# A change to a kernel

A Trainium2 kernel in raw Bass. Each change is traced through the code before it is run; then its result is given, and at the end why.

## The inputs

From the reference program:

~~~python
D_MODEL = 2048
BATCH = 1
SEQ = 256
DEPTH = 1
GRID_W = 64
CTX_LEN = 256
MIX_W = D_MODEL
GDN_W = MIX_W // 2
HYENA_W = MIX_W - GDN_W
GDN_HEADS = 8
GDN_HEAD_DIM = GDN_W // GDN_HEADS
GDN_CONV = 5
GDN_CHUNK = 64
HYENA_CONV = 3
HYENA_EMB = 33
HYENA_FILTER_W = 64
HYENA_DECAY_TARGET = 1e-2
HYENA_FAST_PCT = 0.3
HYENA_SLOW_PCT = 1.5
D_FF = ((8 * D_MODEL // 3 + 255) // 256) * 256
EPS = 1e-6
COL_K = 0
COL_V = COL_K + GDN_W
COL_Q = COL_V + GDN_W
COL_BETA = COL_Q + GDN_W
COL_Z = COL_BETA + 4 * GDN_HEADS
COL_HY = COL_Z + GDN_W
IN_COLS = COL_HY + 3 * HYENA_W
kernel_name = "hybrid_gdn_hyena_prefix_dit_block"
~~~

The reference program's inputs, by name, type and shape:

~~~text
x: float32 [1, 256, 2048]
c: float32 [1, 2048]
ctx: float32 [1, 256, 2048]
c_ctx: float32 [2048]
w_mod: float32 [1, 2048, 12288]
b_mod: float32 [1, 12288]
norm_pre_mix: float32 [1, 2048]
norm_post_mix: float32 [1, 2048]
norm_pre_ffn: float32 [1, 2048]
norm_post_ffn: float32 [1, 2048]
w_in: float32 [1, 2048, 7200]
conv_qkv: float32 [1, 5, 3072]
a_log: float32 [1, 2, 8]
dt_bias: float32 [1, 2, 8]
gdn_norm: float32 [1, 128]
conv_hy: float32 [1, 3, 3072]
conv_hy_b: float32 [1, 3072]
filt_w1: float32 [1, 33, 64]
filt_b1: float32 [1, 64]
filt_freq1: float32 [1, 64]
filt_w2: float32 [1, 64, 64]
filt_b2: float32 [1, 64]
filt_freq2: float32 [1, 64]
filt_w3: float32 [1, 64, 64]
filt_b3: float32 [1, 64]
filt_freq3: float32 [1, 64]
filt_w4: float32 [1, 64, 2048]
hyena_bias: float32 [1, 1024]
w_out: float32 [1, 2048, 2048]
w_gate: float32 [1, 2048, 5632]
w_up: float32 [1, 2048, 5632]
w_down: float32 [1, 5632, 2048]
~~~

## The kernel

This version passes the check below. Parts that the changes do not touch are left out, as marked.

~~~python
from contextlib import ExitStack
import numpy as np
import concourse.bass as bass
from concourse import mybir
F32 = mybir.dt.float32
F32R = mybir.dt.float32r
BF16 = mybir.dt.bfloat16
I32 = mybir.dt.int32
ALU = mybir.AluOpType
ACT = mybir.ActivationFunctionType
P = 128
D = 2048
KT_N = D // P
SEQ = 256
TOK = 512
# ... lines 16 to 31 left out
LEVELS = (1, 2, 4, 8, 16, 32, 64)
RAW_SLOTS, SPLIT_SLOTS = 3, 2
RAW_OF_4 = [0, 1, 2, 1]
class Phase:
    def __init__(self, name, n, iters, raw=None, split=None, joined=False, loads=None):
        self.name, self.n, self.iters, self.joined = name, n, iters, joined
        self.loads = loads or [1] * n
        self.raw = raw or [j % RAW_SLOTS for j in range(n)]
        self.split = split or [j % SPLIT_SLOTS for j in range(n)]
class Stream:
    def __init__(self, phases):
        self.phases, base = {p.name: p for p in phases}, 0
        raw, split = [], []
# ... lines 45 to 51 left out
    def tile(self, p, i, j):
        return p.base + p.n * i + j
# ... lines 54 to 66 left out
    def at(self, t):
        p = next(p for p in reversed(list(self.phases.values())) if t >= p.base)
        return p, (t - p.base) // p.n, (t - p.base) % p.n
# ... lines 70 to 84 left out
        before = sum(1 for t in range(p.base) if self.raw[t] == s)
# ... lines 86 to 90 left out
def host_constants():
# ... lines 92 to 96 left out
    blocks = np.stack([np.where((i // s) % 2 == 0, i >= j, i <= j) for s in LEVELS[1:]])
# ... lines 98 to 103 left out
    C, S = np.cos(t * w), np.sin(t * w)
# ... lines 105 to 118 left out
def build(nc, A, out):
    ctx = ExitStack()
    with ctx:
        base0 = (nc.sbuf_base + 63) // 64 * 64
        KB = 1024
        def at(name, kb, shape, dt=F32):
            return nc.alloc_sbuf_tensor_at(name, shape, dt, offset=base0 + int(kb * KB))
        def sem(name):
            return ctx.enter_context(nc.semaphore(name))
        hh = at("h_hi", 0, [P, KT_N, TOK], F32R)
        hl = at("h_lo", 32, [P, KT_N, TOK], F32R)
# ... lines 130 to 140 left out
        modc = at("mod", 128, [P, 2, 96])
        bmod = at("bmod", 128.75, [P, 96])
# ... lines 143 to 168 left out
        bA, bM, bY, bDT, bD, bBeta = (at(n, G0_ + 1 + 2 * q, [P, NCHUNK, P])
                                      for q, n in enumerate(("A", "M", "YT", "DT", "D", "beta_rows")))
# ... lines 171 to 181 left out
        rqe = at("q_scales", 205.3125, [P, 4])
        ssb = at("sumsq_o", 205.375, [P, 4, 2])
        xc = at("xc", 156, [P, KT_N, TOK])
        xsq = [at(f"x_sq{u}", kb, [P, 4, TOK]) for u, kb in enumerate((188, 148))]
        rr = at("rms", 192, [P, 3, TOK])
# ... lines 187 to 192 stand in the diff
        macc_h = at("w_mod_sum_h", 80, [P, 512])
        mpiece_h = [at(f"w_mod_piece_h{s}", 82 + 2 * s, [P, 512]) for s in range(3)]
        macc_o = at("w_mod_sum_o", 148, [P, 4, 512])
        mtile_o = [at(f"w_mod_tile_o{s}", 188 + 8 * s, [P, TILE]) for s in range(2)]
        macc_d = at("w_mod_sum_d", 22, [P, 512])
        mpiece_d = [at(f"w_mod_piece_d{s}", 24 + 2 * s, [P, 512]) for s in range(4)]
        gb = at("gate_rows", 158.0625, [P, 2, TOK])
# ... lines 200 to 209 left out
        kri = at("k_re_im", 32, [P, KT_N, TOK])[:, :, SEQ:]
# ... lines 211 to 231 left out
        dn = at("down_out", 0, [P, 2, D])
        dsq = at("down_sq", 16, [P, 2, 512])
        r3 = at("rms3", 21, [P, 4, 2])
        dss = at("down_sumsq", 21.0625, [P, 4, 2])
        rdiag = at("rms_diagonal", 20, [P, 2, P])
# ... lines 237 to 243 stand in the diff
        W0, W = Phase("out0", 2, 1), Phase("out", 14, 1)
        Fa0 = Phase("ffa0", 4, 1, [2, 0, 1, 2], [0, 2, 1, 0])
# ... lines 246 to 257 stand in the diff
               "ffa0": in_order("w_ff_t", Fa0, 0), "ffa": in_order("w_ff_t", Fa, 4),
               "ffb": in_order("w_ff_t", Fb, 24)}
        DNK = 11
        kri_d = nc.dram_tensor("k_re_im_spilled", (P, KT_N, SEQ), F32, kind="Internal").ap()
        landed = [sem(f"raw_landed{s}") for s in range(RAW_SLOTS)]
        hi_ready, lo_ready, w_used = sem("w_hi_ready"), sem("w_lo_ready"), sem("w_tile_used")
        head_consts_in = sem("head_consts_in")
        c_in, consts_in, res_in, stored = sem("c_in"), sem("consts_in"), sem("res_in"), sem("stored")
        x_in = [sem(f"x_in{j}") for j in range(4)]
        cs_ready, cs_act, xsq_done, xsum_done, xn_done = sem("c_ready"), sem("c_act"), sem("x_squared"), sem("x_summed"), sem("x_normed")
        xsq_used, xsum_rows = sem("x_sq_used"), sem("x_sum_rows")
        mod_landed = [sem(f"mod_landed{s}") for s in range(len(mraw))]
        lev_in, rates_in, rates_pe, win_ready = sem("lev_in"), sem("window_rates_in"), sem("window_rates_spread"), sem("window_ready")
        mod_used, rows_out, rows_t, mod_cols = sem("mod_tile_used"), sem("mod_rows_out"), sem("mod_rows_t"), sem("mod_cols")
        mpiece_landed, mtile_landed, dpiece_landed = ([sem(f"mod_{n}_landed{s}") for s in range(c)]
                                                      for n, c in (("head", 3), ("out", 2), ("down", 4)))
        first_landed, first_used = [sem(f"mod_first_landed{j}") for j in range(4)], sem("mod_first_used")
# ... lines 275 to 280 stand in the diff
        beta_rows, att_done = sem("beta_rows"), sem("attention_done")
        scan_pe, scan_act, scan_dve = ([sem(f"scan_{n}_{m}") for m in "fb"] for n in ("pe", "act", "dve"))
        o_pe, o_act, o_dve = sem("o_pe"), sem("o_act"), sem("o_dve")
        filt_in, filt_in2, fl_pe, fl_act, fl_dve = (sem("filter_mlp_in"), sem("filter_in"), sem("filter_pe"), sem("filter_act"),
                                                    sem("filter_dve"))
        filt_zero = sem("filter_first_back_tap_zero")
        filt_pad, filt_in_w = sem("filter_rows_padded"), sem("filter_inner_weights_in")
        kri_out, kri_in, dft_in = sem("k_re_im_stored"), sem("k_re_im_back"), sem("dft_back")
        hy_u, hy_p, hy_b, hy_y = sem("hyena_transformed"), sem("hyena_products"), sem("hyena_back"), sem("hyena_out")
        y_hi, y_lo, mix_hi, mix_lo = sem("hyena_hi"), sem("hyena_lo"), sem("mix_hi_ready"), sem("mix_lo_ready")
        wo_free, wo_sq, wo_sum, post1 = sem("out_bank_free"), sem("out_sq"), sem("out_sq_used"), sem("res_done")
        r_ln, r_exp, r_done, h2_s = sem("rms2_log_ready"), sem("rms2_first_ready"), sem("rms2_ready"), sem("h2_scaled")
        s2_sq, s2_sum, h2_f, h2_hi, h2_lo = sem("res_sq"), sem("res_sq_used"), sem("h2_f32"), sem("h2_hi"), sem("h2_lo")
        ff_half, ff_gate = sem("ff_half_out"), sem("ff_gate_summed")
        ff_silu, ff_act, ff_hi, ff_lo = sem("ff_silu"), sem("ff_act"), sem("ff_hi"), sem("ff_lo")
        dn_free, dn_sq, dn_y, dn_r = sem("down_banks_free"), sem("down_sq"), sem("down_last_out"), sem("down_rms_ready")
        dn_t, fin = sem("down_turned"), sem("result_ready")
        LV = range(1, 7)
        STEPS = {"ip": ["tok", "dec", "dT", "kT", "qT", "kk", "u"] + [x for l in LV for x in (f"DN{l}", f"Y{l}", f"UT{l}") if x != "DN1"],
                 "ia": ["lf0", "lf1", "vt", "sq", "e1", "e2", "qn", "kT", "qT", "qe"] + [x for l in LV for x in (f"X{l}", f"Y{l}") if x != "X1"],
                 "iv": ["hv", "nr", "kt", "A", "U0", "D1", "ag"] + [x for l in LV for x in (f"M{l}", f"DT{l}", f"D{l}") if x != "D1"] + ["Z"],
                 "sp": ["z0", "s0", "k1", "z1", "s1", "k2", "z2", "s2", "k3", "z3"],
# ... lines 303 to 318 left out
        def w_sp(e, d, h, name):
            wait_step(e, scan_pe[d], "sp", h, name)
# ... lines 321 to 324 left out
        def w_op(e, h, name):
            wait_step(e, o_pe, "op", h, name)
        def w_ov(e, h, name):
            wait_step(e, o_dve, "ov", h, name)
# ... lines 329 to 335 stand in the diff
        def piece_landed(pairs, u, k):
            s = piece_slot(u, k)
            return 16 * (PAIR_USES[s] * pairs + sum(piece_slot(0, q) == s for q in range(16)) * u
                         + sum(piece_slot(u, q) == s for q in range(k + 1)))
# ... lines 340 to 345 left out
        def bc(a, n=P):
            return a.unsqueeze(2).broadcast_to([a.shape[0], a.shape[1], n])
        def mid(a, m=NCHUNK):
            return a.unsqueeze(1).broadcast_to([a.shape[0], m, a.shape[1]])
        IDN, TRI, ONES = sq[:, 0], (sq[:, 1], sq[:, 2]), sq[:, 3]
        hvv = [t[:].rearrange("p (t c d) -> p t c d", t=7, c=NCHUNK) for t in hv]
        BETA, HALF_BETA, EG, NEG_BETA_EG, E_REM, E_LAST, BETA_GAP = range(7)
        X, Y, Z, F, OO = G[0], G[1], G[2], (G[3], G[4]), G[5]
# ... lines 354 to 374 left out
        def split_hi(e, p, i, j):
            e.wait_ge(landed[p.raw[j]], st.landed(p, i, j))
            e.copy(whi[p.split[j]][:], raw[p.raw[j]][:]).then_inc(hi_ready, 1)
        def split_lo(e, p, i, j):
            e.wait_ge(hi_ready, st.tile(p, i, j) + 1)
            e.tensor_tensor(wlo[p.split[j]][:], raw[p.raw[j]][:], whi[p.split[j]][:].bitcast(F32),
                            ALU.subtract).then_inc(lo_ready, 1)
        def refill(e, split, p, i, j):
            e.wait_ge(w_used, st.tile(p, i, j) + 1)
            for u in st.refill(p, i, j):
                split(e, *u)
        def tile_done(e, p, i, j):
            e.wait_ge(w_used, st.tile(p, i, j) + 1)
        def upper_ready(e, p, i, j):
            e.wait_ge(hi_ready, st.tile(p, i, j) + 1)
        def lower_ready(e, p, i, j):
            e.wait_ge(lo_ready, st.tile(p, i, j) + 1)
        def tile_ready(e, p, i, j):
            upper_ready(e, p, i, j)
            lower_ready(e, p, i, j)
        def mm3(e, o, s, kk, xh, xl, first, last):
            a, b = whi[s][:, kk * P:(kk + 1) * P], wlo[s][:, kk * P:(kk + 1) * P]
            e.matmul(o, a, xh, start=first, stop=False)
            e.matmul(o, a, xl, start=False, stop=False)
            return e.matmul(o, b, xh, start=False, stop=last)
# ... lines 400 to 531 left out
        def uh_pe(pe, h, taps):
            pe.wait_ge(taps_done, taps)
            for t in range(2):
                last = pe.transpose(OO[:, at_chunk(2 + t)], cx1[:, at_chunk(t)], IDN)
# ... lines 536 to 538 left out
        def head_piece(pe, p, i, j, kind, k0, k1):
            n, b = TOK if kind in "kv" else SEQ, O[p.split[j] % 2]
            if k0 == 0:
                wait_count(pe, evac, tile_number(p, i, j) - 1)
            if p is H0 and kind in "kv":
# ... lines 544 to 549 stand in the diff
            if k1 == KT_N:
                last.then_inc(w_used, 1)
        def filter_mlp_pe(pe, l):
            if l:
                pe.wait_ge(fl_act, l)
# ... lines 555 to 604 left out
        def first_out_piece(pe, j, q):
            s = W0.split[j]
            if q == 0:
                tile_ready(pe, W0, 0, j)
                pe.wait_ge(evac, tile_number(W0, 0, j) - 1)
# ... lines 610 to 616 left out
            if q == 3:
                last.then_inc(w_used, 1)
# ... lines 619 to 657 left out
        def tail_pe(pe):
# ... lines 659 to 678 left out
            uh(); pr(0); scan("z0"); pr(1); scan("s0"); inv("tok"); scan("k1"); pr(2); scan("z1"); inv("dec"); scan("s1")
# ... lines 680 to 684 left out
            scan2("k1"); hu(2); scan2("z1"); pr(25); scan2("s1"); pr(26); hb(0); pr(27); scan2("k2"); pr(28); hu(3); pr(29)
# ... lines 686 to 689 left out
        def _(pe):
            def chunk(m, *between):
                for j in range(4):
                    t = 4 * m + j
                    s = MOD_SLOT[t]
                    pe.wait_ge(mod_landed[s], 16 * MOD_SLOT[:t + 1].count(s))
                    if j == 0 and m >= 2:
                        pe.wait_ge(rows_out, m - 1)
                    if t == 28:
                        pe.wait_ge(fl_act, 11)
                    for kk in range(4):
                        last = pe.matmul(mod_bank(m)[32 * kk:32 * kk + 32, :], cpad[:, 4 * j + kk],
                                         mraw[s][:, kk * 512:(kk + 1) * 512], start=(j == 0), stop=(j == 3))
                    last.then_inc(mod_used, 1)
                    if j == 0 and m:
                        rows_to_columns(m - 1)
                    if j < len(between):
                        between[j]()
            def rows_to_columns(m):
                pe.wait_ge(rows_out, m + 1)
# ... lines 710 to 724 stand in the diff
                    last = pe.matmul(G[0][32 * kk:32 * kk + 32, :], ONES[:, 0:32], xsq[j % 2][:, kk], start=(j == 0), stop=(j == 3))
                last.then_inc(xsq_used, 1)
            def squares_sum():
                pe.wait_ge(xsum_rows, 1)
                pe.matmul(G[2][:, :], ONES, rr[:, 2], start=True, stop=True).then_inc(xsum_done, 1)
# ... lines 730 to 750 left out
            def spectra(n0, n1):
                for n in range(n0, n1):
                    spectrum(n)
            def k_part(k0, k1):
                head_piece(pe, H0, 0, 0, "k", k0, k1)
            def v_part(k0, k1):
                head_piece(pe, H0, 0, 1, "v", k0, k1)
            def q_part(k0, k1):
                head_piece(pe, H0, 0, 2, "q", k0, k1)
# ... lines 760 to 762 left out
            mlp(1)
            pe.wait_ge(cs_ready, 1)
            chunk(0, lambda: (squares(0), squares(1), mlp(2)), lambda: (squares(2), spin(2), taps_(0, 3)),
                  lambda: (squares(3), squares_sum(), taps_(3, 8)))
# ... lines 767 to 781 stand in the diff
            first_chunk(1)
            gates_pe(pe, 3)
            q_part(4, 8)
            first_chunk(2)
# ... lines 786 to 788 left out
            head_pe(pe, Hf, 0, 0, 0, 0)
            for i in range(H.iters):
                head_pe(pe, H, i, 0, 2 * i + 1, 1)
                head_pe(pe, H, i, 6, 2 * i + 2, 0)
            tail_pe(pe)
            def out_tile(j):
                pe.wait_ge(wo_free, j + 3)
                mm_term(pe, O[j % 2][:, :SEQ], W, 0, j, lambda k: mh[:, k], lambda k: ml[:, k], 0, 3 * KT_N).then_inc(w_used, 1)
# ... lines 797 to 800 left out
            def keep_warm(n):
                for _ in range(n):
                    pe.matmul(G[5][:, 0:P], ONES, IDN, start=True, stop=True)
            sum_squares(0, 0, True)
            for j in range(W.n):
# ... lines 806 to 823 left out
            def ff_tiles(p, i, m0, j0=0):
                for j in range(j0, 4):
                    b = (O[0], O[1], G[2], G[3])[j]
                    pe.wait_ge(hi_ready, st.tile(p, i, j) + 1)
# ... lines 828 to 830 left out
                    pe.wait_ge(lo_ready, st.tile(p, i, j) + 1)
                    for k in range(KT_N):
                        last = mm_lower(pe, b, p.split[j], k, h2h[:, k], k == KT_N - 1)
                    last.then_inc(w_used, 1)
            tile_ready(pe, Fa0, 0, 1)
            pe.wait_ge(ff_act, 1)
            for k in range(KT_N):
                pe.wait_ge(h2_lo, k + 1)
                for j in range(2):
                    last = mm_pair(pe, O[j], Fa0.split[j], k, h2[:, k], h2h[:, k], k == 0, k == KT_N - 1)
                    if k == KT_N - 1:
                        last.then_inc(w_used, 1)
# ... lines 843 to 847 left out
            for i in range(DN.iters):
                for j in range(DN.n):
# ... lines 850 to 864 left out
                    last.then_inc(w_used, 1)
# ... lines 866 to 926 left out
        def scan_act_(act, h, u, step):
# ... lines 928 to 934 left out
            for d in BOTH:
# ... lines 936 to 939 left out
                if n >= 2:
                    act.copy(vt[d][:, 1], F[d][:, at_chunk(0)]).then_inc(scan_act[d], 1)
        def uh_act(act, h):
            act.wait_ge(uh_t, h + 1)
            act.copy(utok[:, :, bass.ds(h * P, P)], OO[:, 2 * P:4 * P].rearrange("p (t n) -> p t n", t=2)).then_inc(uh_out, 1)
# ... lines 945 to 947 left out
        def filter_evac(act, q):
            part, f, n = q // 4, (q // 2) % 2, q % 2
            act.wait_ge(fl_pe, 12 + q)
            act.copy(kri_f[part][:, f, 2 * n:2 * n + 2], G[3 + q % 3][:, :].rearrange("p (c n) -> p c n", c=2)).then_inc(fl_act, 1)
        @block.scalar
        def _(act):
            act.dma_start(fw[0:EMB, 0:FW], A["filt_w1"]).then_inc(filt_in, 16)
            act.dma_start(fm[0:EMB, 3], A["c_pos"]).then_inc(filt_in, 16)
            act.dma_start(fv[:], A["filt_v"]).then_inc(filt_in, 16)
            act.dma_start(wrates[:], A["c_rates"]).then_inc(rates_in, 16)
            act.dma_start(fw[0:FW, 3 * FW:3 * FW + 2 * HY_CH], A["filt_w4"]).then_inc(filt_in2, 16)
            act.wait_ge(c_in, 32)
            act.activation(cvec[:, 1], cvec[:, 0], ACT.Tanh, scale=0.5).then_inc(cs_act, 1)
            act.dma_start(hb0[:], A["hyena_bias"]).then_inc(filt_in2, 16)
            act.dma_start(dft_f[:], A["c_dft"][:, 0:2]).then_inc(filt_in2, 16)
# ... lines 963 to 967 left out
            def rows_evac(m):
# ... lines 969 to 971 left out
                act.copy(rows[:], mod_bank(m)[:, :]).then_inc(rows_out, 1)
            def h_part(i):
                act.wait_ge(scal_ready, i + 1)
                for k in range(4 * i, 4 * i + 4):
                    act.activation(xc[:, k, 0:SEQ], xc[:, k, 0:SEQ], ACT.Identity, bias=modc[:, 0, k:k + 1],
                                   scale=scal[:, 0, 0, k:k + 1])
                act.drain()
                for k in range(4 * i, 4 * i + 4):
                    act.wait_ge(hx_ready, k + 1)
                    act.copy(hh[:, k], xc[:, k]).then_inc(h_hi, 1)
            def squares(j):
# ... lines 983 to 985 left out
                act.activation(xsq[j % 2][:], xc[:, 4 * j:4 * j + 4], ACT.Square).then_inc(xsq_done, 1)
# ... lines 987 to 993 left out
            act.wait_ge(xsq_used, 4)
            act.activation(rr[:, 2], G[0][:, :], ACT.Copy, scale=1.0 / 32).then_inc(xsum_rows, 1)
            rows_evac(0)
            rows_evac(1)
# ... lines 998 to 1004 stand in the diff
            filter_evac(act, 4)
            rows_evac(3)
            filter_evac(act, 5)
            act.wait_ge(mod_used, 16)
            split_hi(act, H0, 0, 0)
# ... lines 1010 to 1013 left out
            rows_evac(5)
            act.wait_ge(mod_used, 22)
            split_hi(act, H0, 0, 1)
            h_part(2)
# ... lines 1018 to 1024 stand in the diff
            act.activation(gb[32:48, 0], G[2][32:48, :TOK], ACT.Identity, bias=small[32:48, 1:2])
            act.activation(small[32:48, 4:5], small[32:48, 0:1], ACT.Exp)
            act.drain()
            act.activation(gb[32:48, 1], gb[32:48, 0], ACT.Abs)
# ... lines 1029 to 1032 left out
            def evac_qkv(p, i, j, h, t, middle):
                tile_done(act, p, i, j)
# ... lines 1035 to 1039 left out
                o, s = O[p.split[j] % 2], 1 if t == 2 else 2
                view = o[:, :s * SEQ].rearrange("p (s n) -> p s n", s=s)
                act.copy(pre[:, 0:s, 2:2 + SEQ], view)
                act.activation(silu[t][:], view, ACT.Copy, scale=middle).then_inc(evac, 1)
            def evac_z(p, i, j, h):
                tile_done(act, p, i, j)
                wait_count(act, zs_done, h)
                act.copy(zbuf[:], O[p.split[j]][:, :SEQ]).then_inc(evac, 1)
# ... lines 1048 to 1051 left out
            def evac_hy(p, i, j, taps_before, dst, middle, bias):
                tile_done(act, p, i, j)
                act.wait_ge(taps_done, taps_before)
                o = O[p.split[j]][:, :SEQ]
                act.copy(pre[:, 0, 2:2 + SEQ], o)
# ... lines 1057 to 1067 left out
            def first_act():
                act.wait_ge(w_used, st.tile(H0, 0, 0) + 1)
# ... lines 1070 to 1081 left out
                act.copy(rows[:], G[5][:, :]).then_inc(rows_out, 1)
            def head_act(p, i, j0, g, u):
                def re(t):
                    refill(act, split_hi, p, i, j0 + t)
                def rp():
                    if not (isinstance(g, int) and g == 0):
                        act.wait_ge(w_used, st.tile(p, i, j0))
# ... lines 1089 to 1121 left out
            def tail_act():
# ... lines 1123 to 1150 left out
                def mh_(h0, h1):
                    w_ov(act, h1 - 1, "mix")
                    tile_done(act, HT, 0, HT.n - 1)
                    act.copy(mh[:, h0:h1], mixf[:, h0:h1]).then_inc(mix_hi, 1)
                def yh(c):
                    tile_done(act, HT, 0, HT.n - 1)
                    act.wait_ge(hy_y, c + 1)
                    act.copy(mh[:, 8 + 2 * c:10 + 2 * c], x0[:, 2 * c:2 * c + 2]).then_inc(y_hi, 1)
                act.wait_ge(w_used, st.tile(HT, 0, 0))
# ... lines 1160 to 1182 left out
            def root_guess(summed, sums):
                act.wait_ge(summed, KT_N)
                act.activation(r2[:, 0], sums[:, :SEQ], ACT.Ln, bias=small[:, 9:10], scale=1.0 / D).then_inc(r_ln, 1)
# ... lines 1186 to 1200 left out
            def res_squares(k0, k1):
                act.wait_ge(post1, k1)
                if k1 > 8:
                    act.wait_ge(s2_sum, k1 - 8)
                act.activation(xsq2[:, k0 % 8:(k1 - 1) % 8 + 1], xres[:, k0:k1], ACT.Square).then_inc(s2_sq, 1)
# ... lines 1206 to 1227 left out
            for k in range(KT_N):
                act.wait_ge(h2_f, k + 1)
                act.activation(h2h[:, k], h2f[:, k], ACT.Identity, bias=modc[:, 0, 48 + k:49 + k]).then_inc(h2_hi, 1)
            act.activation(fs[:, 0, 0:1], ONES[:, 0:1], ACT.Silu)
            def ff_act_(p, i, m0):
                for u in range(2):
# ... lines 1234 to 1236 left out
                    act.copy(gs[:, u], gate[:, SEQ:]).then_inc(ff_half, 1)
# ... lines 1238 to 1241 left out
                    act.copy(uh[:, u], up[:, SEQ:]).then_inc(ff_half, 1)
                    refill(act, split_hi, p, i, 2 * u + 1)
                    act.wait_ge(ff_act, m + 3)
                    act.copy(fhi[:, bass.ds(m, 1), :], fa[:, u:u + 1]).then_inc(ff_hi, 1)
# ... lines 1246 to 1264 left out
        mulv, addv, subv = ALU.mult, ALU.add, ALU.subtract
# ... lines 1266 to 1367 left out
        def scan_dve_(v, h, u, step):
# ... lines 1369 to 1377 left out
            if step == "mix":
                w_op(v, h, "tr")
                v.wait_ge(zs_done, h + 1)
                v.scalar_tensor_tensor(out=mixf[:, bass.ds(h, 1), :], in0=F[0][:, 0:SEQ].unsqueeze(1), scalar=small[:, 3:4],
                                       in1=zs[:].unsqueeze(1), op0=mulv, op1=mulv).then_inc(o_dve, 1)
# ... lines 1383 to 1397 left out
            for d in BOTH:
# ... lines 1399 to 1407 left out
                else:
                    w_sp(v, d, h, f"k{n}")
                    last = v.scalar_tensor_tensor(out=vt[d][:, 0], in0=F[d][:, at_chunk(1)],
                                                  scalar=hvv[u][:, NEG_BETA_EG, c, d:d + 1], in1=vt[d][:, 0], op0=mulv, op1=addv)
                last.then_inc(scan_dve[d], 1)
        def filter_mlp_dve(v, l):
            v.wait_ge(fl_pe, l + 1)
            v.tensor_scalar(fm[0:FW, 1], G[3][0:FW, 0:SEQ], fv[:, 2 * l:2 * l + 1], fv[:, 2 * l + 1:2 * l + 2], addv, mulv)
            v.drain()
            v.tensor_scalar(fm[0:FW, 2], fm[0:FW, 1], 1 / (2 * np.pi), 12582912.0, mulv, addv)
            v.drain()
            v.tensor_scalar(fm[0:FW, 2], fm[0:FW, 2], 12582912.0, None, subv)
            for c in TWO_PI:
                v.drain()
                v.scalar_tensor_tensor(out=fm[0:FW, 1], in0=fm[0:FW, 2], scalar=-c, in1=fm[0:FW, 1], op0=mulv, op1=addv)
# ... lines 1423 to 1431 left out
        def filter_sums_dve(v):
            v.drain()
            v.tensor_tensor(filt[0:1, 0, 0:HY_CH], filt[0:1, 0, 0:HY_CH], hb0[:], addv)
            v.wait_ge(filt_zero, 1)
            v.drain()
            for t in range(2):
                v.tensor_tensor(ab[:, 0, t], filt[:, t, 0:HY_CH], filt[:, t, HY_CH:], addv)
# ... lines 1439 to 1441 left out
        def _(v):
# ... lines 1443 to 1445 left out
            v.scalar_tensor_tensor(out=cvec[:, 2], in0=cvec[:, 1], scalar=1.0, in1=cvec[:, 0], op0=addv, op1=mulv)
            v.tensor_tensor(sel[:], IDN[:, 0:2], IDN[:, 32:34], addv)
            v.tensor_tensor(strict[:, 0], TRI[1], IDN, subv)
            v.tensor_tensor(strict[:, 1], TRI[0], IDN, subv)
            v.tensor_copy(trir[:], sq[:, 1:3])
# ... lines 1451 to 1464 stand in the diff
                    last = v.scalar_tensor_tensor(out=scal[:, s_, 0, 4 * i:4 * i + 4], in0=modc[:, s_, 16 + 4 * i:20 + 4 * i],
                                                  scalar=1.0, in1=vec[:, 0, 4 * i:4 * i + 4], op0=addv, op1=mulv)
                last.then_inc(scal_ready, 1)
                v.drain()
                for k in range(4 * i, 4 * i + 4):
                    v.tensor_scalar(xc[:, k, SEQ:TOK], xc[:, k, SEQ:TOK], scal[:, 1, 0, k:k + 1], modc[:, 1, k:k + 1],
                                    mulv, addv).then_inc(hx_ready, 1)
            def h_rest(i):
                for k in range(4 * i, 4 * i + 4):
                    v.wait_ge(h_hi, k + 1)
                    v.tensor_tensor(hl[:, k], xc[:, k], hh[:, k].bitcast(F32), subv).then_inc(h_lo, 1)
# ... lines 1476 to 1483 left out
            v.tensor_scalar(rr[:, 1], G[2][:, :], 1.0 / D, EPS, mulv, addv)
            v.drain()
            newton(v, rr[:, 0], rr[:, 1], rr[:, 2])
            mod_columns(1)
            def x_normed(k0, k1):
                for k in range(k0, k1):
                    last = v.tensor_tensor(xc[:, k], xc[:, k], rr[:, 0], mulv)
                return last
# ... lines 1492 to 1498 stand in the diff
            mod_columns(3)
            h_scales(1)
            split_lo(v, H0, 0, 0)
            h_rest(1)
# ... lines 1503 to 1505 left out
            split_lo(v, H0, 0, 1)
# ... lines 1507 to 1516 left out
            v.tensor_scalar(gb[0:16, 0], gb[0:16, 0], 0.5, 0.5, mulv, addv)
            v.scalar_tensor_tensor(out=gb[32:48, 1], in0=gb[32:48, 0], scalar=0.0, in1=gb[32:48, 1], op0=ALU.max, op1=addv)
# ... lines 1519 to 1534 left out
            def conv_silu(h, t):
                v.wait_ge(tanh_st, 3 * h + (t + 1))
                n = silu[t].shape[1]
                v.scalar_tensor_tensor(out=silu[t][:], in0=th[:, 0:n], scalar=1.0, in1=silu[t][:],
                                       op0=addv, op1=mulv).then_inc(silu_done, 1)
            def z_silu(h):
                v.wait_ge(z_tanh, h + 1)
                v.scalar_tensor_tensor(out=zs[:], in0=zs[:], scalar=1.0, in1=zbuf[:], op0=addv, op1=mulv).then_inc(zs_done, 1)
# ... lines 1543 to 1581 left out
            def head_dve(p, i, j0, g, u):
                def re(t):
                    refill(v, split_lo, p, i, j0 + t)
                def rp():
                    if not (isinstance(g, int) and g == 0):
                        v.wait_ge(w_used, st.tile(p, i, j0))
# ... lines 1588 to 1627 left out
            def tail_dve():
# ... lines 1629 to 1671 left out
                v.wait_ge(w_used, st.tile(HT, 0, 0))
# ... lines 1673 to 1696 left out
            def split_half(s):
                p, i, j = third_ff
                v.wait_ge(hi_ready, st.tile(p, i, j) + 1)
# ... lines 1700 to 1722 left out
            for k in range(KT_N):
                v.scalar_tensor_tensor(out=xres[:, k], in0=ot[:, k], scalar=scal2[:, 0, k:k + 1], in1=xres[:, k],
                                       op0=mulv, op1=addv).then_inc(post1, 1)
# ... lines 1726 to 1728 left out
            def h2_rms(k0, k1):
                v.wait_ge(h2_s, k0 // 4 + 1)
                v.tensor_tensor(h2f[:, k0:k1], h2f[:, k0:k1], mid(r2[:, 0], k1 - k0), mulv).then_inc(h2_f, k1 - k0)
            def h2_rest(k0, k1):
                for k in range(k0, k1):
                    v.wait_ge(h2_hi, k + 1)
                    v.scalar_tensor_tensor(out=h2l[:, k], in0=h2f[:, k], scalar=modc[:, 0, 48 + k:49 + k],
                                           in1=h2h[:, k].bitcast(F32), op0=addv, op1=subv).then_inc(h2_lo, 1)
# ... lines 1737 to 1744 left out
            split_half(1).then_inc(lo_ready, 1)
            h2_rest(10, 16)
            v.drain()
            def ff_dve(p, i, m0, lo, l0):
                for u in range(2):
# ... lines 1750 to 1752 left out
                    v.tensor_tensor(gs[:, u], gate[:, :SEQ], gs[:, u], addv).then_inc(ff_gate, 1)
# ... lines 1754 to 1769 left out
            for i in range(DN.iters):
                for j in range(DN.n):
# ... lines 1772 to 1778 left out
                    if n == 3 and q == DN_TILES - 2:
# ... lines 1780 to 1785 left out
                        v.tensor_scalar(r3[:, 3], r3[:, 0], 1.0 / D, EPS, mulv, addv)
# ... lines 1787 to 1790 left out
            v.scalar_tensor_tensor(out=r3[:, 1], in0=dss[:, 3], scalar=1.0 / D, in1=r3[:, 3], op0=mulv, op1=addv)
            v.drain()
            newton(v, r3[:, 0], r3[:, 1], r3[:, 2])
            for t in range(2):
                v.tensor_scalar(rdiag[:, t], IDN, r3[:, 0, t:t + 1], None, mulv).then_inc(dn_r, 1)
            for m, b in enumerate(TURN_BANKS):
                v.wait_ge(dn_t, m + 1)
                for k in (2 * m, 2 * m + 1):
                    v.scalar_tensor_tensor(out=res[:, k], in0=b[:, (k % 2) * SEQ:(k % 2 + 1) * SEQ], scalar=scal2[:, 2, k:k + 1],
                                           in1=xres[:, k], op0=mulv, op1=addv).then_inc(fin, 1)
        @block.gpsimd
        def _(g):
            def piece(n, k):
                return A["w_mod_t"][4 * n + k // 4][:, k % 4 * 512:(k % 4 + 1) * 512]
# ... lines 1805 to 1811 left out
            g.dma_start(fw[0:FW, FW:2 * FW], A["filt_w2"]).then_inc(filt_in_w, 16)
            g.dma_start(fw[0:FW, 2 * FW:3 * FW], A["filt_w3"]).then_inc(filt_in_w, 16)
            g.dma_start(vec[:], A["norms_t"]).then_inc(consts_in, 16)
            g.dma_start(bmod[:], A["b_mod_t"]).then_inc(consts_in, 16)
# ... lines 1816 to 1818 left out
            g.dma_start(small[32:48, 0:1], A["a_log_t"]).then_inc(head_consts_in, 16)
            g.dma_start(small[32:48, 1:2], A["dt_bias_t"]).then_inc(head_consts_in, 16)
            g.dma_start(taps[:], A["conv_qkv_t"]).then_inc(head_consts_in, 16)
            g.dma_start(hytaps[:], A["conv_hy_t"]).then_inc(head_consts_in, 16)
            g.dma_start(hybias[:], A["conv_hy_b_t"]).then_inc(head_consts_in, 16)
# ... lines 1824 to 1832 stand in the diff
            g.wait_ge(first_used, 4)
            g.wait_ge(w_used, st.tile(H0, 0, 1) + 1)
            head_load(0, 0)
            with g.Fori(0, H.iters) as i:
# ... lines 1837 to 1839 left out
            by_pairs = A["w_mod_t"].rearrange("(c g) p (h f) -> g h p c f", g=4, h=2)
# ... lines 1841 to 1846 left out
            tile_done(g, Fb, Fb.iters - 1, Fb.n - 1)
# ... lines 1848 to 1852 left out
        def _(sp):
            def load(p, i, j):
                n = st.free(st.raw, p, i, j)
                if n is not None:
                    sp.wait_ge(lo_ready, n)
                if p is DN:
                    n, q = DN_GROUP(i, j)
                    rows_ = A["w_down_t"].rearrange("(g n b) p f -> g p n b f", n=4, b=4)[n]
                    to = raw[p.raw[j]][:].rearrange("p (n k f) -> p n k f", n=4, k=4)
                    k0 = 4 * q
                    while k0 < 4 * q + 4:
                        k1 = min(4 * q + 4, k0 // DNK * DNK + DNK)
                        sp.dma_start(to[:, :, k0 - 4 * q:k1 - 4 * q],
                                     rows_[:, :, k0 // DNK, k0 % DNK * P:(k0 % DNK + k1 - k0) * P].rearrange("p n (k f) -> p n k f", f=P))\
                            .then_inc(landed[p.raw[j]], 16)
                        k0 = k1
                    return
                    return
                a, first, step = src[p.name]
                sp.dma_start(raw[p.raw[j]][:], a[step * i + first[j]]).then_inc(landed[p.raw[j]], 16)
            def stream(p):
                if p.iters <= 2:
                    for i in range(p.iters):
                        for j in range(p.n):
                            if p is HT and j == 4:
                                sp.wait_ge(macc_used, HEADS - 1)
                                sp.dma_start(dft[:], A["c_dft"]).then_inc(dft_in, 16)
                                tile_done(sp, H, 2, 7)
                                sp.wait_ge(kri_out, 32)
                                sp.dma_start(kri, kri_d).then_inc(kri_in, 16)
                            if p is W and j == 2:
                                sp.wait_ge(hy_b, 4)
                            if p is Fa0 and j == 2:
                                tile_done(sp, HT, 0, HT.n - 1)
                                sp.wait_ge(hy_p, 8)
                                sp.dma_start(xres[:], A["xres_t"]).then_inc(res_in, 16)
                            load(p, i, j)
                else:
                    with sp.Fori(0, p.iters) as i:
                        for j in range(p.n):
                            load(p, i, j)
            def mod_load(t):
                s = MOD_SLOT[t]
                before = [u for u in range(t) if MOD_SLOT[u] == s]
                if before:
                    sp.wait_ge(mod_used, before[-1] + 1)
                if t == 13:
                    sp.wait_ge(xsq_used, 4)
                elif t == 21:
                    sp.wait_ge(xn_done, 1)
# ... lines 1903 to 1909 stand in the diff
            sp.wait_ge(c_in, 32)
            sp.wait_ge(filt_in, 16 * 3)
            def x_load(j):
                sp.dma_start(xc[:, 4 * j:4 * j + 4], A["xc_t"][:, 4 * j:4 * j + 4]).then_inc(x_in[j], 16)
            x_load(0)
            x_load(1)
            for t in range(32):
                mod_load(t)
# ... lines 1918 to 1926 stand in the diff
                    load(H0, 0, 1)
            sp.wait_ge(mod_used, 31)
            load(H0, 0, 2)
            sp.wait_ge(fl_act, 11)
            for part in range(2):
                sp.dma_start(kri_d[:, 8 * part:8 * part + 8], kri_f[part][:].rearrange("p f c n -> p (f c) n")).then_inc(kri_out, 16)
            for p in (Hf, H, HT, W0):
                stream(p)
            stream(W)
            j = W.n - 1
            sp.wait_ge(landed[W.raw[j]], st.landed(W, 0, j))
            for p in (Fa0, Fa, Fb, DN):
                stream(p)
            for m in range(KT_N):
                sp.wait_ge(fin, m + 1)
                sp.dma_start(out[m], res[:, m]).then_inc(stored, 16)
            sp.wait_ge(stored, 16 * KT_N)
def layouts(inputs):
    f = lambda n: np.ascontiguousarray(inputs[n], dtype=np.float32)
    c = np.ascontiguousarray
    a = {}
    kp = lambda w: w.reshape(w.shape[0] // P, P, w.shape[1])
    cols = lambda vct: c(vct.reshape(-1, P).T)
    def blocks(w):
        k, n = w.shape
        return c(w.reshape(k // P, P, n // P, P).transpose(2, 1, 0, 3).reshape(n // P, P, k))
    wm = f("w_mod")[0]
    a["w_mod_t"] = c(wm.reshape(4, 4, P, 24, 512).transpose(3, 0, 2, 1, 4).reshape(96, P, TILE))
    wi = f("w_in")[0]
    W1 = 1024
    k_, v_, q_ = wi[:, 0:W1], wi[:, W1:2 * W1], wi[:, 2 * W1:3 * W1]
# ... lines 1958 to 1966 stand in the diff
    a["w_ff_t"] = c(np.stack([blocks(f("w_gate")[0]), blocks(f("w_up")[0])], 1).reshape(88, P, TILE))
    wd = f("w_down")[0]
    a["w_down_t"] = c(wd.reshape(4, 11, P, 16, P).transpose(3, 0, 2, 1, 4).reshape(64, P, 11 * P))
    x, ctx_ = f("x")[0], f("ctx")[0]
    xt, ct_ = kp(c(x.T)), kp(c(ctx_.T))
    a["xc_t"] = c(np.concatenate([xt, ct_], -1).transpose(1, 0, 2))
    a["xres_t"] = c(xt.transpose(1, 0, 2))
    a["c_t"] = c(np.stack([cols(f("c")[0]), cols(f("c_ctx"))], -1).reshape(P, 2 * KT_N))
    a["norms_t"] = c(np.stack([cols(f(n)[0]) for n in ("norm_pre_mix", "norm_post_mix", "norm_pre_ffn", "norm_post_ffn")], 1))
    a["b_mod_t"] = cols(f("b_mod")[0])
    cq = f("conv_qkv")[0].reshape(KW, 3, HEADS, P)
    a["conv_qkv_t"] = c(cq.transpose(3, 2, 1, 0).reshape(P, HEADS, 15))
    chy = f("conv_hy")[0].reshape(HW_, 3, HEADS, P)[:, [1, 2, 0]]
    a["conv_hy_t"] = c(chy.transpose(3, 2, 1, 0).reshape(P, HEADS, 9))
    a["conv_hy_b_t"] = c(f("conv_hy_b")[0].reshape(3, HEADS, P)[[1, 2, 0]].transpose(2, 1, 0))
    a["a_log_t"] = c(f("a_log")[0].reshape(16, 1))
    a["dt_bias_t"] = c(f("dt_bias")[0].reshape(16, 1))
    a["gdn_norm_t"] = c(f("gdn_norm")[0].reshape(P, 1))
    for n in ("filt_w1", "filt_w2", "filt_w3", "filt_w4"):
        a[n] = f(n)[0]
    a["filt_v"] = c(np.stack([f(n)[0] for n in ("filt_b1", "filt_freq1", "filt_b2", "filt_freq2", "filt_b3", "filt_freq3")]
# ... lines 1988 to 1991 left out
def kernel(**inputs):
# ... lines 1993 to 2002 left out
    return np.ascontiguousarray(o.transpose(2, 0, 1).reshape(1, SEQ, D))
~~~

## The check

Each version is built for the chip and then run in the instruction-level simulator with its race detector on. The run must end, and the outputs must be finite and agree with the reference within bounds. A version can fail by a data race, a semaphore race, a deadlock, NaN or inf, wrong values, a read of memory that it has not written, or a refusal by the build. The simulator fills memory that was never written with NaN and refuses most reads of bytes that still belong to an earlier tile.

## Change 1, to the kernel above

~~~diff
--- before.py
+++ after.py
@@ -187,6 +187,8 @@
         rows = at("mod_rows", 198, [P, TOK])
         cpad = at("c_padded", 201.0625, [P, KT_N, 32])
         sel = at("row_select", 203.0625, [P, 2])
+        gw = at("w_gates", 120, [P, KT_N, 32])
+        gsel = at("gate_select", 200, [P, 2, 2, 16])
         mraw = [at(f"w_mod_raw{s}", kb, [P, TILE]) for s, kb in enumerate((88, 104, 96, 112, 64, 72, 140, 188, 24, 148))]
         mraw_h = [at(f"w_mod_raw_h{j}", kb, [P, TILE]) for j, kb in enumerate((164, 172, 180, 148))]
         MOD_SLOT = [0, 1, 2, 3, 4, 5, 6, 0, 1, 2, 3, 4, 5, 9, 6, 0, 4, 5, 6, 4, 5, 7, 8, 6, 4, 8, 6, 4, 8, 5, 4, 6]
@@ -237,7 +239,6 @@
         res = at("result", 48, [P, KT_N, SEQ])
         G = [ctx.enter_context(nc.psum_tensor(f"g{i}", [P, 512], F32)) for i in range(6)]
         O = [ctx.enter_context(nc.psum_tensor(f"o{i}", [P, 512], F32)) for i in range(2)]
-        GA = Phase("gates", 1, 1, [2], [1])
         H0, Hf = Phase("head0", 3, 1, [2, 1, 0], [0, 3, 0]), Phase("heads_first", 6, 1, [1, 0] * 3, [1, 0] * 3)
         H = Phase("heads", 12, 3, [1, 0] * 6, [1, 0] * 6, joined=True)
         HT = Phase("heads_tail", 11, 1, [1, 0] * 5 + [1], [1, 0] * 5 + [1])
@@ -246,12 +247,12 @@
         Fa, Fb = Phase("ffa", 4, 5, RAW_OF_4, [1, 0] * 2), Phase("ffb", 4, 16, RAW_OF_4, [1, 0] * 2)
         DN_TILES = FF_T // 4
         DN = Phase("down", 44, 1, split=[1, 0] * 22, loads=[2 if q in (2, 5, 8) else 1 for q in range(DN_TILES)] * 4)
-        st = Stream([GA, H0, Hf, H, HT, W0, W, Fa0, Fa, Fb, DN])
+        st = Stream([H0, Hf, H, HT, W0, W, Fa0, Fa, Fb, DN])
         st.plan()
         N_CONST, N_HEAD_CONST = 2, 6
         in_order = lambda a, p, first: (A[a], [first + j for j in range(p.n)], p.n)
         of_heads = lambda h: [7 * (h + 1) + j for j in range(3)] + [7 * h + j for j in range(3, 6)]
-        src = {"gates": in_order("w_gates_t", GA, 0), "head0": in_order("w_heads_t", H0, 0),
+        src = {"head0": in_order("w_heads_t", H0, 0),
                "heads_first": (A["w_heads_t"], of_heads(0), 0), "heads": (A["w_heads_t"], of_heads(1) + of_heads(2), 14),
                "heads_tail": (A["w_heads_t"], [7 * HEADS - 4, 7 * HEADS - 3, 7 * HEADS - 2] + [7 * h + 6 for h in range(HEADS)], 0),
                "out0": in_order("w_out_t", W0, 0), "out": in_order("w_out_t", W, 2),
@@ -275,6 +276,7 @@
         mtile_done, macc_used = sem("mod_late_piece_done"), sem("mod_sum_used")
         scal_ready, hx_ready, h_hi, h_lo = sem("scales_ready"), sem("h_ctx_scaled"), sem("h_hi_ready"), sem("h_lo_ready")
         gates_act, gates_dve, gates_t = sem("gates_act"), sem("gates_dve"), sem("gates_pe")
+        gw_in, gparts, gparts_out, gsum = sem("gate_weights_in"), sem("gate_parts"), sem("gate_parts_out"), sem("gates_summed")
         evac, taps_done, tanh_st, silu_done = sem("head_tile_out"), sem("conv_taps_done"), sem("conv_tanh"), sem("silu_done")
         z_tanh, zs_done, uh_t, uh_out = sem("z_tanh"), sem("z_silu_done"), sem("uh_transposed"), sem("uh_out")
         inv_pe, inv_act, inv_dve = sem("inverse_pe"), sem("inverse_act"), sem("inverse_dve")
@@ -329,7 +331,7 @@
         HEAD_TILES, TAIL_TILES = "kvqzxh", "zxh" + "y" * HEADS
         FIRST_OUT = (0, 1, 2, 3, 4, 5, 6, 8, 9, 10, 11, 12, 13, 14, 15, 7)
         def tile_number(p, i, j):
-            return st.tile(p, i, j) - 1
+            return st.tile(p, i, j)
         PAIR_USES, HEAD_PIECES = (11, 11, 10), 16 * (HEADS - 1)
         def piece_slot(u, k):
             return (k + u) % 3
@@ -544,6 +546,7 @@
                 if k0 == 0:
                     tile_ready(pe, p, i, j)
                 for k in range(k0, k1):
+                    pe.wait_ge(h_lo, k + 1)
                     last = mm3(pe, b[:, :n], p.split[j], k, hh[:, k, :n], hl[:, k, :n], k == 0, k == KT_N - 1)
             else:
                 last = mm_term(pe, b[:, :n], p, i, j, lambda k: hh[:, k, :n], lambda k: hl[:, k, :n], 3 * k0, 3 * k1)
@@ -710,15 +713,18 @@
                 if m:
                     pe.wait_ge(mod_cols, m)
                 for b in range(4):
-                    last = pe.matmul(G[1][:, b * 2:(b + 1) * 2], rows[:, b * P:(b + 1) * P], sel[:], start=True, stop=True)
+                    last = pe.transpose(G[1][:, b * P:(b + 1) * P], rows[:, b * P:(b + 1) * P], IDN)
                 last.then_inc(rows_t, 1)
-            def gates_part(k0, k1):
-                if k0 == 0:
-                    tile_ready(pe, GA, 0, 0)
-                for k in range(k0, k1):
-                    pe.wait_ge(h_lo, k + 1)
-                    last = mm3(pe, G[2][:, :TOK], GA.split[0], k, hh[:, k, :], hl[:, k, :], k == 0, k == KT_N - 1)
-                return last
+            def gates_part(i):
+                if i == 0:
+                    pe.wait_ge(gw_in, 16)
+                pe.wait_ge(h_hi, 4 * i + 4)
+                for g in range(4):
+                    last = pe.matmul(G[2][32 * g:32 * g + 32, :], gw[:, 4 * i + g], xc[:, 4 * i + g], start=(i == 0), stop=(i == 3))
+                last.then_inc(gparts, 1)
+            def gates_sum():
+                pe.wait_ge(gparts_out, 1)
+                pe.matmul(G[2][0:64, :], gsel[:].rearrange("p a q r -> p (a q r)"), rr[:, 2], start=True, stop=True).then_inc(gsum, 1)
             def squares(j):
                 pe.wait_ge(xsq_done, j + 1)
                 for kk in range(4):
@@ -767,15 +773,16 @@
             chunk(1)
             chunk(2, lambda: spectra(0, 2), lambda: spectra(2, 3), lambda: spectra(3, 5), lambda: spectra(5, 7))
             chunk(3, lambda: spectra(7, 8), lambda: spectra(8, 10), lambda: spectra(10, 11), lambda: spectra(11, 13))
-            chunk(4, lambda: spectra(13, 15), lambda: spectra(15, 16), lambda: gates_part(0, 2), lambda: gates_part(2, 4))
-            chunk(5, lambda: k_part(0, 2), lambda: k_part(2, 4), lambda: gates_part(4, 6), lambda: gates_part(6, 8))
-            chunk(6, lambda: k_part(4, 6), lambda: k_part(6, 8), lambda: gates_part(8, 10), lambda: gates_part(10, 12))
-            chunk(7, lambda: k_part(8, 10), lambda: k_part(10, 12), lambda: v_part(0, 2))
+            chunk(4, lambda: spectra(13, 15), lambda: spectra(15, 16), lambda: gates_part(0))
+            chunk(5, lambda: k_part(0, 2), lambda: k_part(2, 4), lambda: gates_part(1))
+            chunk(6, lambda: k_part(4, 6), lambda: k_part(6, 8), lambda: v_part(0, 2), lambda: gates_part(2))
+            chunk(7, lambda: k_part(8, 10), lambda: k_part(10, 12), lambda: v_part(2, 4))
             rows_to_columns(7)
-            v_part(2, 8)
-            gates_part(12, KT_N).then_inc(w_used, 1)
+            v_part(4, 12)
+            gates_part(3)
             k_part(12, KT_N)
-            v_part(8, KT_N)
+            gates_sum()
+            v_part(12, KT_N)
             first_chunk(0)
             gates_pe(pe, 1)
             q_part(0, 4)
@@ -998,7 +1005,6 @@
             filter_evac(act, 0)
             filter_evac(act, 1)
             rows_evac(2)
-            split_hi(act, GA, 0, 0)
             filter_evac(act, 2)
             h_part(0)
             filter_evac(act, 3)
@@ -1018,7 +1024,9 @@
             rows_evac(6)
             rows_evac(7)
             h_part(3)
-            tile_done(act, GA, 0, 0)
+            act.wait_ge(gparts, 4)
+            act.copy(rr[:, 2], G[2][:, :]).then_inc(gparts_out, 1)
+            act.wait_ge(gsum, 1)
             act.wait_ge(gates_dve, 1)
             act.wait_ge(head_consts_in, 16 * N_HEAD_CONST)
             act.activation(gb[0:16, 0], G[2][0:16, :TOK], ACT.Tanh, scale=0.5)
@@ -1451,14 +1459,19 @@
             v.drain()
             v.tensor_scalar(cvec[:, 2], cvec[:, 2], 0.5, None, mulv)
             v.tensor_tensor(sel[:], sel[:], IDN[:, 64:66], addv)
+            v.memset(gsel[:], 0.0)
             v.drain()
+            v.tensor_reduce(gsel[:, :, 0], IDN.rearrange("p (g a r) -> p a r g", g=4, a=2), mybir.AxisListType.X, addv)
             v.tensor_tensor(sel[:], sel[:], IDN[:, 96:98], addv)
             v.tensor_copy(cpad[:, :, 0:2], cvec[:, 2].rearrange("p (k q) -> p k q", q=2)).then_inc(cs_ready, 1)
             def mod_columns(m):
                 c0 = 4 * (m // 2) + 16 * (m % 2)
                 v.wait_ge(rows_t, m + 1)
-                v.tensor_tensor(modc[:, :, c0:c0 + 4], G[1][:, 0:8].rearrange("p (b q) -> p q b", q=2),
-                                bmod[:, c0:c0 + 4].unsqueeze(1).broadcast_to([P, 2, 4]), addv).then_inc(mod_cols, 1)
+                v.tensor_reduce(modc[:, :, c0:c0 + 4], G[1][:, :].rearrange("p (b g r) -> p r b g", b=4, g=4)[:, 0:2],
+                                mybir.AxisListType.X, addv).then_inc(mod_cols, 1)
+                v.drain()
+                v.tensor_tensor(modc[:, :, c0:c0 + 4], modc[:, :, c0:c0 + 4],
+                                bmod[:, c0:c0 + 4].unsqueeze(1).broadcast_to([P, 2, 4]), addv)
             def h_scales(i):
                 v.drain()
                 for s_ in range(2):
@@ -1492,7 +1505,6 @@
             x_normed(0, 4)
             h_scales(0)
             x_normed(4, 8)
-            split_lo(v, GA, 0, 0)
             mod_columns(2)
             h_rest(0)
             x_normed(8, KT_N).then_inc(xn_done, 1)
@@ -1824,9 +1836,10 @@
             g.dma_start(small[:, 2:3], A["gdn_norm_t"]).then_inc(head_consts_in, 16)
             g.wait_ge(mod_used, 32)
             for j in range(4):
-                if j < 2:
-                    g.wait_ge(h_lo, (8, KT_N)[j])
-                elif j == 3:
+                if j < 3:
+                    g.wait_ge(h_lo, (8, 12, KT_N)[j])
+                    g.wait_ge(gparts, (2, 3, 4)[j])
+                else:
                     g.wait_ge(kri_out, 32)
                 g.dma_start(mraw_h[j][:], A["w_mod_t"][48 + j]).then_inc(first_landed[j], 16)
             g.dma_start(lev[:].bitcast(F32), A["c_lev"]).then_inc(lev_in, 16)
@@ -1903,7 +1916,7 @@
                 elif t == 22:
                     sp.wait_ge(fl_act, 11)
                 elif t == 29:
-                    sp.wait_ge(lo_ready, 3)
+                    sp.wait_ge(lo_ready, 2)
                 sp.dma_start(mraw[s][:], A["w_mod_t"][4 * (t // 8) + 16 * (t // 4 % 2) + t % 4]).then_inc(mod_landed[s], 16)
             sp.dma_start(cvec[:, 0], A["c_t"]).then_inc(c_in, 16)
             sp.dma_start(sqt[:], A["c_sq"]).then_inc(c_in, 16)
@@ -1918,9 +1931,9 @@
                 if t < 2:
                     x_load(t + 2)
                 if t == 10:
+                    sp.dma_start(gw[:].rearrange("p k n -> p (k n)"), A["w_gates_t"]).then_inc(gw_in, 16)
+                elif t == 17:
                     sp.wait_ge(fl_dve, 11)
-                    load(GA, 0, 0)
-                elif t == 17:
                     load(H0, 0, 0)
                 elif t == 23:
                     sp.wait_ge(mod_used, 21)
@@ -1958,9 +1971,7 @@
     ba = wi[:, 3 * W1:3 * W1 + 32]
     z_ = wi[:, 3 * W1 + 32:4 * W1 + 32]
     hy = wi[:, 4 * W1 + 32:]
-    gates = np.zeros((D, P), np.float32)
-    gates[:, 0:16], gates[:, 32:48] = ba[:, 0:16], ba[:, 16:32]
-    a["w_gates_t"] = blocks(gates)
+    a["w_gates_t"] = c(ba.reshape(KT_N, P, 32).transpose(1, 0, 2).reshape(P, KT_N * 32))
     parts = [blocks(w) for w in (k_, v_, q_, z_, hy[:, W1:2 * W1], hy[:, 2 * W1:], hy[:, 0:W1])]
     a["w_heads_t"] = c(np.stack(parts, 1).reshape(56, P, TILE))
     a["w_out_t"] = blocks(f("w_out")[0])
~~~

### Trace

1. The hunks in order.
 - Allocations: `gw` [P,16,32] at 120 KB (2 KB) and `gsel` [P,2,2,16] at 200 KB (256 B).
 - Phase `GA` leaves the stream and `src`, so every `st.tile` falls by one. `tile_number` loses its `- 1`.
 - New semaphores: `gw_in`, `gparts`, `gparts_out`, `gsum`.
 - `head_piece` gains `h_lo` waits per k.
 - `rows_to_columns` does four 128-wide transposes into G[1].
 - `gates_part(i)` does four matmuls into the quadrants of G[2] from `gw` and `xc`. `gates_sum` folds `rr[:, 2]` with `gsel`.
 - The PE order changes in chunks 4 to 7 and after them.
 - ACT drops the GA split and copies G[2] to `rr[:, 2]`.
 - DVE builds `gsel`, reduces G[1] into `modc`, and drops the GA split.
 - GpSimd's waits change to h_lo 8/12/16 plus gparts 2/3/4.
 - SP: t == 29 waits lo_ready 2. `gw` loads at t == 10, and the fl_dve wait moves to t == 17.
 - The host layout of `w_gates_t` becomes [P, 512].

2. Counts. H0 had base 1 and now has base 0. `tile_number(H0,0,1)` was 2-1 = 1 and is now 1, so the evac waits keep their values. The t == 29 wait was for GA, H0.0 and H0.1 (3); with GA gone it is 2. The other printed waits use `st.tile(...)`, and `st.plan()` works from the list. H0.0 is now the first user of raw[2], and its load at t == 17 still waits fl_dve 11, which guarded GA's load before. This closes.

3. Gate algebra. The host gives gw[p,k,n] = ba[128k+p, n]. Trip i = 0 puts k = 0,1,2,3 into partitions 0, 32, 64, 96 with start. i = 1 adds k = 4..7, and i = 3 adds 12..15 with stop. Partition 32g+c then holds the sum over k = g mod 4 of column c. `IDN.rearrange("p (g a r) -> p a r g", g=4, a=2)` has r = 16, so its reduction is 1 where p = 32g+16a+r. In `gsel` this is column 32a+r, with the q = 1 half zero from the memset. Output row 32a+r is the full sum for column 16a+r: rows 0..15 and 32..47, exactly where the old zero-padded weights put them and where ACT reads. Correct.

4. Is the four-quadrant accumulation safe in one bank? The Trainium skill's PSUM page says `first_mm` clears per bank and written quadrant. Each 32-row output owns one quadrant, so four starts do not clear each other. Nothing printed writes G[2] between parts, and the old gates accumulation held it over the same chunks. `squares_sum` used G[2] earlier: DVE reads it before `newton`, then x_normed, hx_ready, h_hi, which `gates_part(0)` awaits. Closed.

5. Does PE read the finished h in `xc`? ACT scales `xc[:, k, 0:SEQ]`, drains, waits `hx_ready` k+1 (the DVE half), copies to hh and increments `h_hi`. `pe.wait_ge(h_hi, 4 * i + 4)` therefore covers both halves of all four k.

6. Who overwrites `xc` (156..188, 2 KB per k)? mraw_h[0] at 164..172 is k 4..7 and waits h_lo 8 and gparts 2. mraw_h[1] is k 8..11, with 12 and 3. mraw_h[2] is k 12..15, with 16 and 4. mraw_h[3] at 148..156 lies outside and keeps kri_out. `gb` at 158.0625..162.0625 covers parts of k 1..3. ACT writes it after gsum. An unseen DVE initialisation after h_scales(3) would follow rows_t 8, which PE raises after parts 0..2; the skill states that MATMULs complete in program order. Closed for the printed writers.

7. `rr[:, 2]` is 196..198. mraw slot 7 and xsq[0] end at 196, and `rows` starts at 198. Its earlier users, ACT's scaled copy of G[0] into it, the `squares_sum` matmul and newton's scratch, precede hx_ready, hence ACT's h_part(3), hence the copy. PE waits gparts_out before reading it and before overwriting G[2][0:64]; ACT waits gsum before reading G[2]. Neither a race nor a bank collision.

8. Does k_part read hl too early without the old gates waits? `pe.wait_ge(h_lo, k + 1)` covers k and v, and h_lo implies h_hi. q_part starts after v_part(12, KT_N), which waited 16. Closed.

9. Deadlock in the new PE order? Chunk 4, j = 2 needs h_hi 4, from mod_columns(0) and (1), whose rows are transposed in chunks 1 and 2. Chunk 5, j = 2 needs h_hi 8; the old code needed h_lo 6 at that same spot, so h_part(1) was already under way. Chunk 6, j = 2 is the earlier v_part(0,2): it needs H0.1 split. SP loads it near t == 23 after mod_used 21, and ACT splits it after rows_evac(5) and mod_used 22, both met by then. DVE's split_lo follows h_rest(1) and three lines left out. If they are mod_columns(4), (5) and h_scales(2), rows_t 6 comes at chunk 6, j = 0, in time. The old gates_part(8,10) at this same point already demanded h_lo 10. At j = 3, h_hi 12 is asked after h_part(2), where the old code asked for h_lo 12 by the end. After chunk 7, gparts 4 needs only h_hi 16; ACT reaches its gparts wait after h_part(3), and PE's gates_sum comes after gates_part(3) and k_part. No cycle. GpSimd's gparts waits come before first_chunk(0), and gates_part(3) does not need mraw_h. No cycle there either.

10. rows_to_columns: G[1] column 128b+32g+r holds rows[32g+r, 128b+p]. The view `p r b g` cut to r 0:2 reduces over g into [P,2,4], the same sum that `sel` made. fp32 in and fp32 PSUM out is legal, and 512 columns fill one bank. `rows` is fully written by ACT's copy.

11. `mod_cols` now fires on the reduction, before the bias add. PE uses it to reuse G[1], which only the reduction reads. A drain separates reduction and add. Readers of `modc` in h_part go through scal_ready, raised after h_scales' drain. Any other mod_cols waiter that reads modc is left out.

12. `gsel`: memset, drain, reduce. PE first reads it long after cs_ready and after DVE's many later drains and h_lo increments. The reduce is a legal 3-D free pattern in SBUF. The skill pages do not give the order of its axis and op arguments.

13. Space at 120..122 KB. mraw slots reach 112..120, modc starts at 128, and macc_h uses 80..88. The holders of 120..128 are left out. Could raw[2] be there, so that H0.0's load at t == 17 kills gw? The waits hint otherwise: t == 29 into 72 KB waits H0.1's split (raw[1]), and H0.2 waits mod_used 31, the last use of 64 KB (raw[0]), which suggests raw[2] at 80. GpSimd's wait on H0.1's w_used before head_load (80..88) fits an H0.1 split half there too. 120 may still be a split half or a filter buffer; this stays open. `gsel` at 200..200.25 sits between rows (ending at 200) and cpad (201.0625); that gap's other holders are also left out.

14. Weighing. No printed line yields a fault: counts, algebra, quadrant flags and the xc overlays all close. The riskiest new access is PE's late read of `xc`, closed by the `gparts` waits before the mraw_h loads. What remains is the unseen tenant of 120 KB or 200 KB, which could show as a race or as a refused read. The forecast is a pass.

Verdict before the run: it passes the check (chance of passing: 77 in 100).

### Result

The version passed the check.

## Why change 1 passed

A near version failed with a data race:

~~~text
RaceCondition: Single-core race (core 0)
READ(h_lo_50) without proper synchronization with prior op WRITE(h_lo_50) which is DVE instruction #115, but this READ is only synchronized with DVE instructions through #114.
Prior Instruction I-10070 : DVE TensorTensor wait:S[h_hi_ready]>=9 out=[dt.float32r@h_lo_50_set+4096:[[8192, 128], [1, 512]]] in=[dt.float32@xc_131_set+4096:[[8192, 128], [1, 512]], dt.float32@h_hi_49_set+4096:[[8192, 128], [1, 512]]] op=AluOpType.subtract  update:S[h_lo_ready]++1
[cut]
~~~

From that version to this one:

~~~diff
--- before.py
+++ after.py
@@ -547,4 +547,5 @@
                     tile_ready(pe, p, i, j)
                 for k in range(k0, k1):
+                    pe.wait_ge(h_lo, k + 1)
                     last = mm3(pe, b[:, :n], p.split[j], k, hh[:, k, :n], hl[:, k, :n], k == 0, k == KT_N - 1)
             else:
~~~

The easiest place to break was the low part of h. In the old code `gates_part` waited `h_lo` for every k, and `gates_part(8, 10)` ran in chunk 6, ahead of `k_part(8, 10)` in chunk 7. Those waits also covered `hl` for `k_part`. The new `gates_part` multiplies `xc` and, of the semaphores of h, waits only `h_hi`, so that cover is gone. `tile_ready` waits only for the weight split.

The line that replaces it is `pe.wait_ge(h_lo, k + 1)`, before each `mm3` of the k and v tiles. The near version differs only by that line. Its message names a DVE subtract that waits `h_hi_ready` >= 9 and writes `h_lo_50` at element 4096. With 512 elements per k, that is `hl[:, 8]`, written in `h_rest(2)`. The read was ordered only through DVE #114, and the write is #115. The printed message does not name the reader; it is likely the first `mm3` of `k_part(8, 10)`. The rule, that a cross-engine read needs a wait reaching its writer, is in the message and in the skill's overview.

The raw `xc` read is held by `pe.wait_ge(h_hi, 4 * i + 4)` before it, and by `g.wait_ge(gparts, (2, 3, 4)[j])` before the loads that reuse those bytes.

On a chip. No chip run of this version is shown, and a pass in the simulator leaves that open.

The trace in hindsight. The forecast was right. Step 8 decided it: it asked whether `k_part` reads `hl` too early without the old gates waits, and closed on the added line, which is what the near run shows. Step 4 closes the quadrant risk by the PSUM page's `first_mm` rule, and steps 5 to 7 close the `xc` and `rr[:, 2]` risks in the main by printed waits.

No step that bears on the verdict is false. Step 13 has one slip: it gives `macc_h` 80..88 KB, but `macc_h` takes 80..82 and the three `mpiece_h` buffers take 82..88.

Step 13 guessed the places of `raw[2]` and the split halves. Steps 6, 9 and 11 rested in part on left-out lines: the `gb` initialisation, the lines around `split_lo`, and other `mod_cols` waiters. The pass settles for the simulator that `gw` at 120 KB and `gsel` at 200 KB clash with no live data, that the `tensor_reduce` argument order is accepted, and that the new PE order does not deadlock.

To carry over. When one consumer on an engine stops waiting for an operand, check whether later instructions on that engine relied on its waits for the same buffer, and find the line that now waits for each slice before its first read.
